# A change to a kernel

A Trainium2 kernel in raw Bass. Each change is traced through the code before it is run; then its result is given, and at the end why.

## The inputs

From the reference program:

~~~python
D_MODEL = 1024
BATCH = 1
SEQ = 128
DEPTH = 4
DEC_BATCH = 1
DEC_SEQ = 256
PAST_LEN = 128
GRID_W = 64
N_MIXERS = 3
N_ATTN_LAYERS = (DEPTH + 2) // 3
N_POOL_LAYERS = (DEPTH + 1) // 3
N_RET_LAYERS = DEPTH // 3
HEAD_DIM = 128
N_HEADS = D_MODEL // HEAD_DIM
N_KV_HEADS = 2
Q_BLOCK = 128
ROPE_THETA = 10000.0
POOL_WINDOWS = (2, 4, 8, 16)
POOL_GROUP = D_MODEL // 4
RET_HEADS = 8
RET_DK = D_MODEL // RET_HEADS
RET_DV = 2 * RET_DK
RET_CHUNK = 128
N_GROUPS = 4
EXPERTS_PER_GROUP = 4
N_EXPERTS = N_GROUPS * EXPERTS_PER_GROUP
D_EXPERT = 256
TOP_K_IN_GROUP = 2
EPS = 1e-6
kernel_name = 'hybrid_diffusion_trunk_step'
~~~

The reference program's inputs, by name, type and shape:

~~~text
x_prompt: float32 [1, 128, 1024]
x_sample: float32 [1, 256, 1024]
cache_k: float32 [1, 2, 128, 2, 128]
cache_v: float32 [1, 2, 128, 2, 128]
state_ret: float32 [1, 1, 2, 8, 128, 256]
c: float32 [1, 1024]
c_ctx: float32 [1024]
norm1: float32 [4, 1024]
norm2: float32 [4, 1024]
w_ada: float32 [4, 1024, 6144]
b_ada: float32 [4, 6144]
attn_w_qkv: float32 [2, 1024, 1536]
attn_q_norm: float32 [2, 128]
attn_k_norm: float32 [2, 128]
attn_w_o: float32 [2, 1024, 1024]
pool_w: float32 [1, 4, 256, 256]
pool_scale: float32 [1, 1024]
ret_w_in: float32 [1, 1024, 6144]
ret_decay_logit: float32 [1, 2, 8]
ret_norm: float32 [1, 2048]
ret_w_out: float32 [1, 2048, 1024]
moe_w_router_g: float32 [4, 1024, 4]
moe_b_router_g: float32 [4, 4]
moe_w_router_e: float32 [4, 1024, 16]
moe_b_router_e: float32 [4, 16]
moe_w_gate: float32 [4, 16, 1024, 256]
moe_w_up: float32 [4, 16, 1024, 256]
moe_w_down: float32 [4, 16, 256, 1024]
norm_f: float32 [1024]
~~~

## The kernel

This version passes the check below. Parts that the changes do not touch are left out, as marked.

~~~python
from contextlib import ExitStack
import numpy as np
D = 1024
KD = D // 128
SEQ, DEC, PAST = 128, 256, 128
TILES = (SEQ + DEC) // 128
T = TILES * 128
COND = (0, 1, 1)
DEPTH = 4
HEADS, KV, HD = 8, 2, 128
NQKV = (HEADS + 2 * KV) * HD
NQK = HEADS + KV
RH, RK, RV = 8, 128, 256
GROUPS, PER = 4, 4
EXPERTS = GROUPS * PER
FE = 256
CAP = 64
SLOTS = 2 * CAP
PAIRS = EXPERTS // 2
SUB = 32
ROWS = PAIRS + 1
# ... lines 22 to 29 left out
WIDE_P = 6 * D // WIDE
WINDOWS = (2, 4, 8, 16)
REACH = max(WINDOWS) // 2
RING = 6
DUOS = PAIRS // 2
PIECES = KD // 2
SPAN = 128 + REACH
def shape_constants():
    p = np.arange(128, dtype=np.float32)
    ident = np.eye(128, dtype=np.float32)
# ... lines 40 to 53 left out
    base = np.concatenate([ident, tri, iota, sel, tie, caps, halfpow, quad, steps, lower, first, np.broadcast_to(numbers, (128, UNITS)),
# ... lines 55 to 74 left out
    return {"k_base": base, "k_ret": ret, "k_rope": rope,
            "k_pool": np.ascontiguousarray(np.stack(pool, axis=1)).astype(np.float32)}
def expert_layouts(inputs):
    both = np.stack([np.asarray(inputs["moe_w_" + n]) for n in ("gate", "up")], axis=2)
    both = both.reshape(DEPTH, EXPERTS, 2, 2, KD // 2, 128, FE).transpose(3, 0, 1, 5, 4, 2, 6)
    down = np.asarray(inputs["moe_w_down"]).reshape(DEPTH, EXPERTS, 2, 128, 2, D // 2).transpose(0, 1, 3, 4, 2, 5)
    return {"gate_up_halves": np.ascontiguousarray(both).reshape(2, DEPTH, EXPERTS, 128, KD * FE),
            "down_rows": np.ascontiguousarray(down).reshape(DEPTH, EXPERTS, 128, 2 * D)}
# ... lines 83 to 85 left out
def build_trunk(nc, A, O, depth=DEPTH):
# ... lines 87 to 91 left out
    PE, V, S, G = nc.tensor, nc.vector, nc.scalar, nc.gpsimd
    size = lambda shape: 4 * int(np.prod(shape))
    top = [-(-nc.sbuf_base // 64) * 64]
    def place(name, shape, dt=F, at=None):
        off = top[0] if at is None else at
        if at is None:
            top[0] = off + -(-size(shape) // 32) * 32
        return nc.alloc_sbuf_tensor_at(name, [128] + list(shape), dt, offset=off), off + -(-size(shape) // 32) * 32
    def keep(name, shape, dt=F):
        return place(name, shape, dt)[0]
    x = keep("x", [TILES, D])
    ring_at = top[0]
    panel = [keep(f"panel{i}", [KD, 512]) for i in range(4)]
    gu_ring = [place(f"gate_up_weights{i}", [2, KD // 2, 2, FE], at=ring_at + i * size([KD, 512]))[0] for i in range(4)]
    dn_at = top[0]
    dn_ring = [keep(f"down_weights{i}", [2, 2, D // 2]) for i in range(4)]
    dn2_at = dn_at + 2 * size([2, D])
    ada_ring = panel[2:4] + [place("ada_panel_third", [KD, 512], at=dn_at)[0]]
    gate_at = top[0]
    gate_bc = keep("mixer_gate", [2, D])
# ... lines 112 to 132 left out
    moe_gate = keep("moe_gate", [2, D])
    Pm = keep("P", [TILES, 2 * SLOTS], R)
# ... lines 135 to 139 left out
    def region(*items, start=base):
        out, at = [], start
        for name, shape, *dt in items:
            t, at = place(name, shape, *(dt or [F]), at=at)
            out.append(t)
        assert at <= nc.sbuf_usable_end, (at, nc.sbuf_usable_end)
        return out, at
    (xs_in, hT), mix0 = region(("x_scaled_in", [TILES, D]), ("hT", [KD, T]))
    (xs_mid,), _ = region(("x_scaled_mid", [TILES, D]), start=mix0 + size([NQKV]))
    def x_scaled(n, t):
        return xs_in[:, t, :] if n % 2 == 0 else xs_mid[:, t, :]
    (qkv, kT, ckv, rope), att0 = region(
        ("qkv", [TILES, NQKV]), ("kT", [KV, 512]), ("cache_rows", [2, KV * HD]), ("rope_tab", [2, 256]),
        start=mix0)
    (gqk, stat), _ = region(("qk_gain", [2, HD]), ("attn_stat", [96]), start=small_at)
    (rope_late, gqk_late), _ = region(("rope_tab_late", [2, 256]), ("qk_gain_late", [2, HD]), start=mix0 + 2 * size([TILES, D]))
    (prob, probT, ropet_late), dn_end = region(("prob", [2, 896]), ("probT", [2, 896]), ("rope_t_late", [4 * HD]), start=dn2_at)
    assert dn_end <= dn2_at + 2 * size([2, D])
    (first_qkv,), dn_end = region(("first_qkv_panel", [KD, 512]), start=dn2_at)
    assert dn_end <= dn2_at + 2 * size([2, D])
    (sqv, ropet), _ = region(("qk_sq", [NQK * HD]), ("rope_t", [NQK * HD]), start=dn2_at)
    (oT, qT), _ = region(("oT", [HEADS, T]), ("qT", [HEADS, T]))
    (row_sums,), _ = region(("row_sums", [2, 2, WIDE]), start=base + size([HEADS, T]))
    ones_strip = vecs[:, 0, 0:63]
    (pool_m,), _ = region(("pool_table", [4, 2 * SPAN]), start=mix0 + 2 * size([TILES, D]))
    (yTo, rMT), dn_end = region(("yT_odd", [RH, T]), ("ret_mask", [RH, 128]), start=dn2_at)
    assert dn_end <= dn2_at + 2 * size([2, D])
    (rqT, rkT), tmp_end = region(("ret_qT", [T]), ("ret_kT", [T]), start=tmp_at)
    assert tmp_end <= tmp_at + size([2, 512])
    (rqkv, rg, rkd, rqf, rqb, rST, rs0, rs1, rso, rof, kret), _ = region(
# ... lines 170 to 172 left out
        ("ret_o", [TILES, RV]), ("k_ret_sb", [6 * 128 + 2]), start=mix0)
    (rsm,), _ = region(("ret_small", [192]), start=small_at)
    rq, rk, rv = rqkv[:, :, 0:RK], rqkv[:, :, RK:2 * RK], rqkv[:, :, 2 * RK:512]
    (rnorm, rdf, rdb), dn_end = region(("ret_gain", [RH, RV]), ("ret_dec_f", [RH, 128]), ("ret_dec_b", [RH, 128]),
                                       start=dn_at)
    assert dn_end <= dn_at + 2 * size([2, D])
    (yTe,), _ = region(("yT_even", [RH, T]))
    (ybuf, ue, rank_u, share_u, weighted), y_end = region(("y_rows", [2, D]), ("unit_expert_hot", [UNITS, EXPERTS]),
                                                ("unit_rank", [TILES, UNITS]), ("unit_share", [TILES, UNITS]),
# ... lines 182 to 187 stand in the diff
    assert early_end <= tmp_at + size([2, 512])
    gdiff = moe_gate[:, 1, :]
    uprod = lpart[:, 0:UNITS * EXPERTS].rearrange("p (u e) -> p u e", e=EXPERTS)
    (ring,), hg_end = region(("hT_gathered", [RING, 2, 2 * SLOTS]))
    assert hg_end <= base + size([TILES, D])
    blocks = ring[:].rearrange("p (b s) c n -> p b (s c n)", b=3)
    hgt, hg_alone, more_table = ybuf[:, 1, :], gate_bc[:, 1, :].rearrange("p (k s) -> p k s", k=KD), gate_bc[:, 1, 0:T]
    (ofin,), _ = region(("y_final", [TILES, D]), start=mix0)
    y_rows = nc.dram_tensor("y_by_slot", (EXPERTS * CAP + 128, D), F, kind="Internal").ap()
    gate_rows = nc.dram_tensor("gate_rows", (2, 2, D), F, kind="Internal").ap()
    tmp_row = tmp[:].rearrange("p a n -> p (a n)")
    ytok = [tmp_row, ybuf[:, 1, :], blocks[:, 0, :], blocks[:, 1, :], tmp_row, blocks[:, 2, :]]
    ident, tri, iota = kb[:, 0:128], kb[:, 128:256], kb[:, 256:384]
    sel = kb[:, 384:386]
    tie = kb[:, 386:390]
    at = 390
    caps, at = kb[:, at:at + QUADS - 1], at + QUADS - 1
    hpow, quad, at = kb[:, at:at + 32], kb[:, at + 32:at + 64], at + 64
    steps, at = kb[:, at:at + STEPS], at + STEPS
    lower, at = kb[:, at:at + EXPERTS * EXPERTS].rearrange("p (a b) -> p a b", a=EXPERTS), at + EXPERTS * EXPERTS
    unit_first, unit_number, at = kb[:, at:at + UNITS], kb[:, at + UNITS:at + 2 * UNITS], at + 2 * UNITS
    slot0, past0, at = kb[:, at:at + EXPERTS], kb[:, at + EXPERTS:at + 2 * EXPERTS], at + 2 * EXPERTS
    in_cap, in_sub = kb[:, at:at + 1], kb[:, at + 1:at + 2]
    biasT = vT[:, 96:288]
    ps = [nc.alloc_psum_tensor(f"bank{i}", [128, 512], F) for i in range(8)]
    sems = {}
    def sem(name):
        if name not in sems:
            sems[name] = nc.alloc_semaphore(name)
        return sems[name]
# ... lines 218 to 260 left out
    ada_w = A["w_ada"].rearrange("l (k p) n -> l p k n", p=128)
    qkv_w = A["attn_w_qkv"].rearrange("l (k p) n -> l p k n", p=128)
    wo_w = A["attn_w_o"].rearrange("l (k p) n -> l p k n", p=128)
    rin_w = A["ret_w_in"].rearrange("l (k p) n -> l p k n", p=128)
    rout_w = A["ret_w_out"].rearrange("l (k p) n -> l p k n", p=128)
    gu_w, dn_w = A["gate_up_halves"], A["down_rows"]
# ... lines 267 to 298 left out
    def load_panel(sp, s, src_of, i=0, per=0):
        dst = panel[s % 2]
        parts = src_of(dst)
        for n, (d, a) in enumerate(parts):
            sp.dma_start(d, a).then_inc(sem(f"panel_landed{s % 2}"), 48 - 16 * (len(parts) - 1) if n == 0 else 16)
    LATE_PARTS = (0, 2, 1)
# ... lines 305 to 307 left out
    def panel_source(kind, l, i):
        a = l // 3
        if kind == "ada":
            if l < 3:
                return lambda d: [(d[:, KD // 2 * half:KD // 2 * (half + 1), :],
                                   A["ada_panels"][l, i, half].rearrange("p (k n) -> p k n", n=WIDE)) for half in range(2)]
            return lambda d: [(d[:, :, 0:ADA_N], ada_w[l, :, :, ds(i * ADA_N, ADA_N)])]
        if kind == "attn" and not isinstance(i, int) or kind == "attn" and i < 3:
            part = LATE_PARTS[i] if l else i
            return lambda d: [(d[:, :, :], qkv_w[a, :, :, part * 512:(part + 1) * 512])]
        if kind == "attn":
            return lambda d: [(d[:, :, :], wo_w[a, :, :, (i - 3) * 512:(i - 2) * 512])]
        if kind == "pool":
            pw = A["pool_w"][a].rearrange("g (c p) n -> p (g c) n", p=128)
# ... lines 322 to 334 left out
    P_count = lambda l, g: (DUOS + 1) * l + g + 1
    piece_count = lambda l, g, c: PIECES * (DUOS + 1) * l + PIECES * g + c + 1
    half_count = lambda l, g, c: PIECES // 2 * (DUOS + 1) * l + PIECES // 2 * g + c // 2 + 1
    pieces_in = lambda q: (q // 2 + 1, 2 * (q % 2))
    piece_slots = lambda g: SLOTS if g == DUOS else 2 * SLOTS
    def piece_place(g, c):
        if g == DUOS:
            return ring[:, RING - 2 + c // 2, :, c % 2 * SLOTS:(c % 2 + 1) * SLOTS]
        return ring[:, (PIECES * g + c) % RING]
    def slot_free(eng, l, g, c):
        s = PIECES * g + c
        if g == DUOS:
            eng.wait_ge(sem("row_gateup"), ROWS * l + 2 * (g - 1))
        elif s >= RING:
            eng.wait_ge(sem("row_gateup"), ROWS * l + 2 * ((s - RING) // PIECES) + 2)
    rows_of = lambda l, q: PAIRS // 2 * l + q // 2
# ... lines 351 to 357 left out
    def load_second_row(sp, l, before):
        ks = KD // 4
        w = gu_w[0][l, 5].rearrange("p (k a f) -> p k a f", a=2, f=FE)
        for part, (free, n, landed, by) in enumerate((("row_quarter", l + 1, "quarter_landed", 16), ("row_gateup_half", before, "gu00_landed", 32))):
            sp.wait_ge(sem(free), n)
            sp.dma_start(gu_ring[GU_OF[0][1]][:, 0, ks * part:ks * part + ks], w[:, ks * part:ks * part + ks]).then_inc(sem(landed), by)
# ... lines 364 to 374 left out
    def load_row(sp, l, q, e0, e1, ready=(None, None)):
        for half in range(2):
            for s, e in enumerate((e0, e1)):
# ... lines 378 to 380 left out
    def load_row_down(sp, l, q, e0, e1):
        for s, e in enumerate((e0, e1)):
            load_down(sp, l, e, DN_OF[q % 2][s], f"dn{q % 2}_landed")
    def load_rest(sp, l, n):
        before = ROWS * l + PAIRS - 1
        experts = [sp.value_load(unit_ids[0:1, l, i:i + 1], min_val=0, max_val=EXPERTS - 1) for i in range(n)]
        for half in range(2):
            sp.wait_ge(sem(("row_gateup_half", "row_gateup")[half]), before)
            for i, e in enumerate(experts):
# ... lines 390 to 392 left out
        for i, e in enumerate(experts):
# ... lines 394 to 396 left out
    def _(sp):
# ... lines 398 to 413 left out
        def load_first_half(sp, f, l, half):
# ... lines 415 to 417 left out
            for n, (d, a) in enumerate(parts):
                sp.dma_start(d[:, ks, :], a[:, ks, :]).then_inc(sem(name), 48 - 16 * (len(parts) - 1) if n == 0 else 16)
        def load_gates(l):
            sp.wait_ge(sem("gate_rows_stored"), 16 * (l - 1))
            for into, v, name in ((gate_bc, 0, "mixer_gate_landed"), (moe_gate, 1, "moe_gate_landed")):
                sp.dma_start(into[:], gate_rows[v:v + 1].broadcast_to([128, 2, D])).then_inc(sem(name), 16)
# ... lines 424 to 429 left out
        sp.dma_start(vecs[0:96, 0, :], A["vectors"]).then_inc(sem("const_landed"), 16)
        sp.dma_start(vecs[0:96, 1:3, :], A["b_ada"].rearrange("l (c n) -> (l c) n", n=128)
                     .rearrange("(a r) n -> r a n", a=2)).then_inc(sem("const_landed"), 16)
        sp.dma_start(kb[:], A["k_base"]).then_inc(sem("const_landed"), 16)
        sp.dma_start(x[:, 0, :], A["x_prompt"][0]).then_inc(sem("x_landed"), 16)
        sp.dma_start(x[:, 1:3, :], A["x_sample"][0].rearrange("(a p) n -> p a n", p=128)).then_inc(sem("x_landed"), 16)
# ... lines 436 to 622 left out
        at = 30 - 2 * (idx - lo)
# ... lines 624 to 885 left out
    def pe_pool_turn(pe, l, t):
# ... lines 887 to 890 left out
        for half, scaled in enumerate(("xs_dve", "xs_act")):
            pe.wait_ge(sem(scaled), TILES * n + t + 1)
            for k in range(4 * half, 4 * half + 4):
                lhs, g = xs[:, k * 128:(k + 1) * 128], k // 2
                if t == 0:
                    for lo, at in ((0, 0), (64, SPAN + REACH + 64)):
                        last = PE.matmul(ps[half][:, k % 4 * 128 + lo:k % 4 * 128 + lo + 64], lhs, pool_m[:, g, at:at + 64],
# ... lines 898 to 900 left out
                elif t == 1:
                    PE.matmul(ps[POOL_BANKS[g]][:, k % 2 * DEC:k % 2 * DEC + SPAN], lhs, pool_m[:, g, 0:SPAN],
                              start=k % 2 == 0, stop=False)
                else:
                    for lo, hi in ((0, 2 * REACH), (2 * REACH, SPAN)):
                        last = PE.matmul(ps[POOL_BANKS[g]][:, k % 2 * DEC + DEC - SPAN + lo:k % 2 * DEC + DEC - SPAN + hi], lhs,
                                         pool_m[:, g, SPAN + lo:SPAN + hi], start=False, stop=k % 2 == 1 and hi == SPAN)
                    if k % 2 == 1:
                        last.then_inc(sem("hT_ps"), 1)
    def pe_pool(pe, l):
        f, n = first_panel["mix", l], 2 * l
        pe.wait_ge(sem("table_landed"), 16)
# ... lines 913 to 918 left out
        for i, bank in enumerate((0, 1, 4)):
# ... lines 920 to 945 left out
    def pe_retention(pe, l):
# ... lines 947 to 977 left out
        def mix(h):
            atleast(pe, "ret_in_sb", 3 * h + 3)
            atleast(pe, "ret_yT_sb", 2 * h)
            for t in range(TILES):
                PE.transpose(ps[5][:, t * 128:(t + 1) * 128], rq[:, t, :], ident)
            for t in range(TILES):
                last = PE.transpose(ps[6][:, t * 128:(t + 1) * 128], rk[:, t, :], ident)
# ... lines 985 to 991 left out
            for n, t in enumerate((0, 0, 1, 2)):
# ... lines 993 to 1006 left out
        def turn_y(h):
            pe.wait_ge(sem("ret_y"), h + 1)
            for c in range(2):
                for t in range(TILES):
                    last = PE.transpose(ps[6 - c][:, t * 128:(t + 1) * 128], rof[:, t, c * 128:(c + 1) * 128], ident)
                last.then_inc(sem("ret_yT_ps"), 1)
        project_qkv(0, True)
        PE.matmul(ada_pile.rearrange("p (k w) -> p k w", k=KD), ident, cond[:, :, 0:ADA_H // KD], start=True, stop=False)
# ... lines 1015 to 1022 left out
        def output(half, part):
            s = f + 2 * RH + 2 * half + part
            panel_landed(pe, s)
            for t in range(TILES):
                if (half, part, t) == (1, 1, 2):
                    pe_turn(pe, 2 * l + 1, 0)
                for k in range(8):
                    src = (yTe, yTo)[k % 2]
                    last = PE.matmul(ps[3 * half + t][:], src[:, 4 * part + k // 2, t * 128:(t + 1) * 128],
                                     panel[s % 2][:, k, :], start=part == 0 and k == 0,
                                     stop=part == 1 and k == 7)
                if part == 1:
                    last.then_inc(sem("proj_done"), 1)
            if part == 0:
# ... lines 1037 to 1049 left out
    def pe_route(pe, l):
# ... lines 1051 to 1073 left out
        def tokens(t):
            for half in range(2):
                for k in range(4):
                    last = PE.transpose(ps[2 * t + half][:, k * 128:(k + 1) * 128],
                                        hT[:, 4 * half + k, t * 128:(t + 1) * 128], ident)
# ... lines 1079 to 1097 left out
    def pe_gather(pe, half, signal):
        for t in range(TILES):
            for n, part in enumerate((hhi, hlo)):
                last = PE.matmul(ps[half][:], Pm[:, t, 0:SLOTS], part[:, t, half * 512:half * 512 + 512],
                                 start=t == 0 and n == 0, stop=t == TILES - 1 and n == 1)
        last.then_inc(sem(signal), 1)
    def pe_gathered_T(half):
        for k in range(4):
            at = half * 512 + k * 128
            last = PE.transpose(ps[half][:, k * 128:(k + 1) * 128], hgt[:, at:at + 128], ident)
        return last
    def pe_first_piece(pe, l):
        pe.wait_ge(sem("h_hi"), 2 * TILES * (l + 1))
        if l:
            pe.wait_ge(sem("row_hg_act"), half_count(l, 0, 0) - 1)
        for n, part in enumerate((hhi, hlo)):
            for t in range(TILES):
# ... lines 1115 to 1118 left out
                else:
                    pe.wait_ge(sem("row_P"), P_count(l, 0))
                for kk in range(2):
                    last = PE.matmul(ps[0][:, 2 * SLOTS * kk:2 * SLOTS * (kk + 1)], part[:, t, kk * 128:(kk + 1) * 128], Pm[:, t, :],
                                     start=t + n + kk == 0, stop=t * n * kk == TILES - 1)
        last.then_inc(sem("row_gather"), 1)
    def pe_piece(pe, l, g, c):
        if c == 0:
            pe.wait_ge(sem("row_P"), P_count(l, g))
# ... lines 1128 to 1131 left out
        if l or g or c > 1:
            pe.wait_ge(sem(("row_hg_act", "row_hg_dve")[c % 2]), half_count(l, g, c) - 1)
        table = Pm[:, :, SLOTS:2 * SLOTS] if g == DUOS else Pm[:]
        wide = piece_slots(g)
        for kk in range(2):
            at = (2 * c + kk) * 128
            for n, part in enumerate((hhi, hlo)):
                for t in range(TILES):
                    if g == 0 and n and kk == 0:
                        pe.wait_ge(sem("h_lo"), 2 * TILES * l + TILES * (c // 2) + t + 1)
# ... lines 1142 to 1147 stand in the diff
    def pe_gateup(pe, hT_of, k, tiles, early=False):
        width = 128 // len(tiles)
        for s, w in enumerate(tiles):
            last = PE.matmul(ps[2][width * s:width * s + width, :], hT_of(k)[:, width * s:width * s + width],
                             early_half[:, k] if early and s == 0 and k < KD // 2 else gu_ring[w][:, 2 * k // KD, k % (KD // 2)],
                             start=k == 0, stop=k == KD - 1)
        return last
    def pe_act_T(pe, signal):
        for c in range(2):
            last = PE.transpose(ps[3][:, c * 128:c * 128 + 128], act[:, c * 128:(c + 1) * 128], ident)
        last.then_inc(sem(signal), 1)
    def pe_down(pe, half, tiles):
        width = 128 // len(tiles)
        for c in range(2):
            for s, w in enumerate(tiles):
# ... lines 1163 to 1165 left out
    def pe_table_T():
        for t in range(TILES):
            last = PE.transpose(ps[4][:, t * 128:(t + 1) * 128], weighted[:, t, :], ident)
# ... lines 1169 to 1174 left out
                PE.matmul(ps[2 * t + half][:], table[:, t * 128:(t + 1) * 128], y[:, half * 512:half * 512 + 512],
                          start=True, stop=True).then_inc(sem(signal), 1)
    def pe_row(pe, l, q, passes):
        n, m = ROWS * l + q, rows_of(l, q) + 1
        last_row = q == PAIRS
        gu_tiles, dn_tiles = ((2, 3, 0, 1), (0, 1, 2, 3)) if last_row else (GU_OF[q % 2], DN_OF[q % 2])
# ... lines 1181 to 1187 stand in the diff
                    pe.wait_ge(sem(f"rest_gu{2 * k // KD}_landed"), 32 * (l + 1))
                elif q == 2 and k == 0:
                    pe.wait_ge(sem("early_landed"), 16 * (l + 1))
                    pe.wait_ge(sem("quarter_landed"), 16 * (l + 1))
                else:
# ... lines 1193 to 1196 left out
                pe.wait_ge(sem("gu00_landed"), 32 * m)
            last = pe_gateup(pe, lambda k: row_hT(q, k), k, gu_tiles, q == 2)
            if q == 0 and k == KD // 4 - 1:
                last.then_inc(sem("row_quarter"), 1)
            if k == KD // 2 - 1:
# ... lines 1202 to 1208 stand in the diff
            pe_table_T().then_inc(sem("unit_PT"), 1)
        if last_row:
            if 1 <= l < depth - 1:
                pe.wait_ge(sem("mods_ready"), l + 4)
                for i in range(4):
                    v = (2, 5)[i // 2]
                    last = PE.transpose(ps[5][0:KD, i * 128:(i + 1) * 128], mods[:, v * KD:(v + 1) * KD, i % 2], ident)
                last.then_inc(sem("vectors_ps"), 1)
            pe.wait_ge(sem("units_known"), l + 1)
            passes.append(pe.value_load(extra[0:1, 2 * l + 1:2 * l + 2], min_val=0, max_val=QUADS - 1))
        pe.wait_ge(sem("row_act"), n + 1)
# ... lines 1220 to 1226 stand in the diff
            pe.wait_ge(sem("rest_dn_landed"), 32 * (l + 1))
        elif q == 2:
            pe.wait_ge(sem("down_half_landed"), 32 * (l + 1))
        else:
            pe.wait_ge(sem(f"dn{q % 2}_landed"), 32 * m)
# ... lines 1232 to 1267 left out
    def _(pe):
        pe.wait_ge(sem("const_landed"), 48)
        for a in range(3):
            last = PE.transpose(ps[0][:, a * 96:(a + 1) * 96], vecs[0:96, a, :], ident[0:96, 0:96])
# ... lines 1272 to 1279 left out
        for l in range(depth):
# ... lines 1281 to 1286 left out
            for c in range(1, PIECES):
# ... lines 1288 to 1296 left out
        for half in range(2):
            for q in range(4):
                last = PE.matmul(ps[6 + half][:, q * 128:(q + 1) * 128],
                                 vT[:, 72 + 4 * half + q:73 + 4 * half + q].broadcast_to([128, 128]), ident,
# ... lines 1301 to 1307 left out
    def _(dve):
# ... lines 1309 to 1346 left out
        def mean_square_low(n, t):
            dve.wait_ge(sem("ssq"), squares(n, t, True))
            step(V.tensor_scalar(msq[:, 4 + t:5 + t], ssq[:, 4 + t:5 + t], 1.0 / D, EPS, ALU.mult, ALU.add))
        def mean_square(n, t):
            dve.wait_ge(sem("ssq"), squares(n, t))
            if n % 2:
                V.scalar_tensor_tensor(msq[:, t:t + 1], ssq[:, t:t + 1], 1.0 / D, msq[:, 4 + t:5 + t], ALU.mult, ALU.add)\
                    .then_inc(sem("msq"), 1)
                return
            V.tensor_scalar(msq[:, t:t + 1], ssq[:, t:t + 1], 1.0 / D, EPS, ALU.mult, ALU.add).then_inc(sem("msq"), 1)
# ... lines 1357 to 1429 left out
        def attention(l):
# ... lines 1431 to 1435 left out
            for i, (h0, h1) in enumerate(((0, 4), (4, 8), (8, NQK))):
# ... lines 1437 to 1617 left out
        def retention(l):
            decay_tables()
            dve.wait_ge(sem("table_landed"), 32)
# ... lines 1621 to 1634 left out
            with dve.Fori(0, RH) as h:
# ... lines 1636 to 1645 left out
                for n, (t, d) in enumerate(((0, 0), (0, 1), (1, 0), (2, 1))):
# ... lines 1647 to 1802 left out
        def prompts(l):
# ... lines 1804 to 1807 left out
            for i in range(2):
                o = slice(CAP * i, CAP * i + CAP)
                V.tensor_tensor(latent[o, 0:PAIRS], in_cap[o, :].broadcast_to([CAP, PAIRS]),
                                prompt[o, :].rearrange("p (r i) -> p i r", i=2)[:, i, :], ALU.is_ge)
            step(V.tensor_tensor(gdiff, moe_gate[:, 1, :], moe_gate[:, 0, :], ALU.subtract))
        def unit_prompts():
# ... lines 1814 to 1817 left out
            for i in range(4):
                o = slice(SUB * i, SUB * i + SUB)
                last = V.tensor_tensor(latent[o, PAIRS:ROWS], in_sub[o, :], bound[o, i:i + 1], ALU.is_ge)
            step(last)
        def low_part(l, half, t):
            o = slice(half * 512, half * 512 + 512)
            dve.wait_ge(sem("h_hi"), 2 * (TILES * l + t) + half + 1)
            V.tensor_tensor(hlo[:, t, o], ps[2 * t + half][:], hhi[:, t, o].bitcast(F), ALU.subtract).then_inc(sem("h_lo"), 1)
# ... lines 1826 to 1842 left out
        def token_slots(l):
# ... lines 1844 to 1859 left out
            for i, oh in enumerate((oh1, oh2)):
# ... lines 1861 to 1876 left out
        def weigh(at, u, signal):
            split = lambda a: a.rearrange("p t (u c) -> p t u c", u=4)
            V.tensor_tensor(split(weighted[:]), split(Pm[:, :, at:at + SLOTS].bitcast(F)), share_u[:, :, u].unsqueeze(3).broadcast_to([128, TILES, 4, SUB]), ALU.mult)\
                .then_inc(sem(signal), 1)
        def place(into, table, u, units_n, signal, from_n=0, slots=SLOTS, by_tile=None):
            width = slots // units_n
            for t in range(TILES):
                last = V.tensor_tensor(into[:, t, :].rearrange("p (s c) -> p s c", s=units_n),
# ... lines 1885 to 1890 left out
        def row_place(l, g):
            dve.wait_ge(sem("row_gather"), piece_count(l, g - 1, PIECES - 1))
            if g < DUOS:
                place(Pm, rankm, 4 * g, 4, "row_P", 0, 2 * SLOTS)
            else:
# ... lines 1896 to 1902 stand in the diff
            if q in (2, 4, 6):
                row_place(l, q // 2 + 1)
            if q == PAIRS - 1:
                weigh(SLOTS, slice(0, 4), "unit_weights")
            dve.wait_ge(sem("row_silu"), n + 1)
# ... lines 1908 to 1919 left out
        def last_row(l):
            n = ROWS * l + PAIRS
            dve.wait_ge(sem("row_y"), 2 * n)
            step(V.scalar_tensor_tensor(grow[:], gdiff, latent[:, PAIRS:ROWS], moe_gate[:, 0, :], ALU.mult, ALU.add))
# ... lines 1924 to 1944 left out
        def more(n, p):
            bound = rt[:, 428:428 + UNITS]
            atleast(dve, "o_gather", 2 * n)
            place(Pm[:, :, 0:SLOTS], rank_u, 4 + 4 * p, 4, "o_P")
# ... lines 1949 to 2038 left out
        for l in range(depth):
# ... lines 2040 to 2056 left out
            place(Pm, rt[:, 192:240].rearrange("p (t e) -> p t e", t=TILES), 0, 4, "row_P", 1, 2 * SLOTS, "first_P")
# ... lines 2058 to 2068 left out
            for q in range(ROWS):
                if q < PAIRS:
                    row(l, q)
                else:
                    passes.append(dve.value_load(extra[0:1, 2 * l + 1:2 * l + 2], min_val=0, max_val=QUADS - 1))
                    last_row(l)
# ... lines 2075 to 2085 left out
                elif q == PAIRS - 1 and l + 1 < depth:
# ... lines 2087 to 2091 left out
    def _(act_e):
        e = act_e
        def square(n, t):
# ... lines 2095 to 2108 left out
            o = slice(512 if n % 2 else 0, D)
            into = hgt if n and n % 2 == 0 and t == 0 else x_scaled(n, t)
            S.activation(into[:, o], x[:, t, o], ACT.Square, accum_out=ssq[:, t:t + 1]).then_inc(sem("ssq"), 1)
# ... lines 2112 to 2118 left out
        def scale_high(n, t):
            e.wait_ge(sem("rstd"), TILES * n + t + 1)
            S.activation(x_scaled(n, t)[:, 512:1024], x[:, t, 512:1024], ACT.Copy, scale=rstd[:, t:t + 1])\
# ... lines 2122 to 2132 left out
        def norm(l, sub):
# ... lines 2134 to 2140 left out
            for what, t in order.split():
# ... lines 2142 to 2150 left out
                elif what == "k":
                    e.dma_start(kret[:], A["k_ret"]).then_inc(sem("ret_const"), 16)
                    e.dma_start(rsm[:, 0:16], A["ret_decay_logit"].rearrange("l a h -> l (a h)").broadcast_to([128, 16])).then_inc(sem("ret_const"), 16)
                elif what == "p":
                    e.wait_ge(sem("logit_parts_ps"), TILES * l + t + 1)
                    S.activation(lpart[:, t * 128:(t + 1) * 128], ps[2 * t + 1][:, 0:128], ACT.Copy)\
                        .then_inc(sem("logit_parts"), 1)
                elif what == "u":
                    e.wait_ge(sem("hT_ps"), 2 * TILES * n + 2)
                    for k in range(4, KD):
                        last = S.activation(hT_out(k, 0), ps[1][:, (k - 4) * 128:(k - 3) * 128], ACT.Copy, scale=mod_col(1, k, 0))
                    last.then_inc(sem("hT_act"), 1)
                elif what == "v":
                    e.wait_ge(sem("hT_ps"), 2 * TILES * n + 3 + t)
                    for k in range(2 * t, 2 * t + 2):
                        last = S.activation(hT[:, k, SEQ:T], ps[POOL_BANKS[t]][:, k % 2 * DEC:k % 2 * DEC + DEC], ACT.Copy,
# ... lines 2167 to 2179 left out
        def gate_half(done, into, i, bank):
            e.wait_ge(sem("gate_ps"), done + 1)
            S.activation(into[:, i // 2, i % 2 * 512:i % 2 * 512 + 512], ps[bank][:], ACT.Copy).then_inc(sem("gate_bc"), 1)
        def pile_copy():
            e.wait_ge(sem("ada_product"), STATIC_ADA + RH)
            e.wait_ge(sem("gate_rows_stored"), 16)
            S.activation(mpan[:, 0:ADA_H], ada_pile, ACT.Copy).then_inc(sem("ada_evac"), 1)
        def stack_copy(i):
            e.wait_ge(sem("ada_product"), STACKS[i][1])
            atleast(e, "ada_col", i)
            S.activation(mpan[:], ps[7][:], ACT.Copy).then_inc(sem("ada_evac"), 1)
        def attention(l):
            a = l // 3
            e.dma_start(ckv[:, 0, :], A["cache_k"][0, a].rearrange("s h d -> s (h d)")).then_inc(sem("cache_landed"), 16)
            e.dma_start(ckv[:, 1, :], A["cache_v"][0, a].rearrange("s h d -> s (h d)")).then_inc(sem("cache_landed"), 16)
            e.dma_start(gqk[:, 0, :], A["attn_q_norm"][a:a + 1, :].broadcast_to([128, HD])).then_inc(sem("attn_landed"), 16)
            e.dma_start(gqk[:, 1, :], A["attn_k_norm"][a:a + 1, :].broadcast_to([128, HD])).then_inc(sem("attn_landed"), 16)
            e.dma_start(rope[:], A["k_rope"]).then_inc(sem("attn_landed"), 32)
            def panel_rows(i):
                for t in range(TILES):
                    e.wait_ge(sem("proj_done"), prj_base[l] + 3 * i + t + 1)
                    S.activation(qkv[:, t, i * 512:(i + 1) * 512], ps[QKV_BANKS[i][t]][:], ACT.Copy).then_inc(sem("qkv_sb"), 1)
# ... lines 2202 to 2209 left out
            for h in range(NQK):
# ... lines 2211 to 2215 left out
                if h < HEADS:
                    S.activation(qT[:, h, :], b[:, 0:T], ACT.Copy).then_inc(sem("qkT_sb"), 1)
                else:
                    S.activation(kT[:, h - HEADS, 0:128], b[:, 0:128], ACT.Copy)
                    S.activation(kT[:, h - HEADS, 128:256], b[:, 384:512], ACT.Copy)
                    S.activation(kT[:, h - HEADS, 256:512], b[:, 128:384], ACT.Copy).then_inc(sem("qkT_sb"), 1)
# ... lines 2222 to 2225 left out
            def soft(h):
# ... lines 2227 to 2231 left out
                for u, (src, lo, hi) in enumerate(units):
# ... lines 2233 to 2235 left out
            def probs_T(h):
# ... lines 2237 to 2240 left out
                S.activation(probT[:, h % 2, 0:512], ps[4][:], ACT.Copy).then_inc(sem("probT_sb"), 1)
                e.wait_ge(sem("probT_ps"), 2 * n + 2)
                S.activation(probT[:, h % 2, 512:896], ps[5][:, 0:384], ACT.Copy).then_inc(sem("probT_sb"), 1)
# ... lines 2244 to 2246 left out
            for h in range(HEADS):
# ... lines 2248 to 2252 left out
                S.activation(oT[:, h, :], ps[6][:, 0:T], ACT.Copy).then_inc(sem("oT_sb"), 1)
                if l == 0 and h == 5:
                    stack_copy(3)
        def late_tables():
            a = (depth - 1) // 3
            e.dma_start(gqk_late[:, 0, :], A["attn_q_norm"][a:a + 1, :].broadcast_to([128, HD])).then_inc(sem("attn_landed"), 16)
            e.dma_start(gqk_late[:, 1, :], A["attn_k_norm"][a:a + 1, :].broadcast_to([128, HD])).then_inc(sem("attn_landed"), 16)
            e.dma_start(rope_late[:], A["k_rope"]).then_inc(sem("attn_landed"), 32)
        def late_attention(l):
            a = l // 3
            e.dma_start(ckv[:, 0, :], A["cache_k"][0, a].rearrange("s h d -> s (h d)")).then_inc(sem("cache_landed"), 16)
            e.dma_start(ckv[:, 1, :], A["cache_v"][0, a].rearrange("s h d -> s (h d)")).then_inc(sem("cache_landed"), 16)
            def panel_rows(i, j):
                o, t = LATE_PARTS[i] * 512, LATE_TILES[i][j]
                e.wait_ge(sem("proj_done"), prj_base[l] + 3 * i + j + 1)
                S.activation(qkv[:, t, o:o + 512], ps[LATE_BANKS[i][j]][:], ACT.Copy).then_inc(sem("qkv_sb"), 1)
            def queries(h, place, bank):
                e.wait_ge(sem("qkT_ps"), NQK * a + place)
                S.activation(late_qT(h), ps[bank][:, 0:T], ACT.Copy).then_inc(sem("qkT_sb"), 1)
            def keys(g, place):
                b = ps[g]
                e.wait_ge(sem("qkT_ps"), NQK * a + place)
                S.activation(kT[:, g, 0:128], b[:, 0:128], ACT.Copy)
                S.activation(kT[:, g, 128:256], b[:, 384:512], ACT.Copy)
                S.activation(kT[:, g, 256:512], b[:, 128:384], ACT.Copy).then_inc(sem("qkT_sb"), 1)
            def soft(h):
# ... lines 2279 to 2283 left out
                for u, (src, lo, hi) in enumerate(units):
# ... lines 2285 to 2287 left out
            def probs_T(h):
# ... lines 2289 to 2292 left out
                S.activation(probT[:, h % 2, 0:512], ps[4][:], ACT.Copy).then_inc(sem("probT_sb"), 1)
                e.wait_ge(sem("probT_ps"), 2 * n + 2)
                S.activation(probT[:, h % 2, 512:896], ps[5][:, 0:384], ACT.Copy).then_inc(sem("probT_sb"), 1)
            def output_T(h):
                e.wait_ge(sem("oT_ps"), HEADS * a + h + 1)
                S.activation(oT[:, h, :], ps[6][:, 0:T], ACT.Copy).then_inc(sem("oT_sb"), 1)
# ... lines 2299 to 2325 left out
        def retention(l):
            e.dma_start(rnorm[:].rearrange("p h v -> p (h v)"), A["ret_norm"].broadcast_to([128, RH * RV])).then_inc(sem("table_landed"), 16)
# ... lines 2328 to 2341 left out
            st_in, st_out = A["state_ret"], O["new_state_ret"]
            e.wait_ge(sem("mask_done"), RH)
            with e.Fori(0, RH) as h:
# ... lines 2345 to 2347 left out
                for t in (0, 2):
                    S.activation(rqkv[:, t, :], ps[t][:], ACT.Copy).then_inc(sem("ret_in_sb"), 1)
# ... lines 2350 to 2352 left out
                S.activation(rkT[:], ps[6][:, 0:T], ACT.Copy).then_inc(sem("ret_T_sb"), 1)
                e.wait_ge(sem("ret_U_ps"), h + 1)
                atleast(e, "state_stored", 16 * h)
                S.activation(rso[:], ps[5][:].rearrange("p (a v) -> p a v", a=2), ACT.Copy).then_inc(sem("ret_state_out"), 1)
# ... lines 2357 to 2360 left out
                for c in range(2):
                    e.wait_ge(sem("ret_yT_ps"), 2 * h + c + 1)
                    S.activation((yTe, yTo)[c][:, ds(h, 1), :].rearrange("p o t -> p (o t)"), ps[6 - c][:, 0:T], ACT.Copy)\
                        .then_inc(sem("ret_yT_sb"), 1)
            pile_copy()
        def route(l):
            if l % 3 == 2:
                atleast(e, "state_stored", 16 * RH)
            for m in range(2 * TILES):
                t, half = divmod(m, 2)
                e.wait_ge(sem("h_tokens"), 2 * TILES * l + m + 1)
                S.activation(hhi[:, t, half * 512:half * 512 + 512], ps[m][:], ACT.Copy).then_inc(sem("h_hi"), 1)
            S.preload_act_table(ACT.Exp)
        def gate_shares(l):
            e.wait_ge(sem("route_exp_in"), l + 1)
            S.activation(rt[:, 385:400], rt[:, 370:385], ACT.Exp).then_inc(sem("route_exp"), 1)
# ... lines 2377 to 2383 stand in the diff
            e.wait_ge(sem("row_gateup"), n + 1)
            if n:
                e.wait_ge(sem("row_act"), n)
            S.activation(silu[:], ps[2][:, 0:FE], ACT.Silu).then_inc(sem("row_silu"), 1)
            if q < PAIRS:
# ... lines 2389 to 2391 left out
                e.wait_ge(sem("row_down"), 2 * n)
            S.activation(actT[:], ps[3][:, 0:256].rearrange("p (c s) -> p c s", c=2), ACT.Copy).then_inc(sem("row_actT_sb"), 1)
            if q == PAIRS - 1:
                e.wait_ge(sem("unit_PT"), l + 1)
                S.activation(lpart[:], ps[4][:, 0:T], ACT.Copy).then_inc(sem("unit_PT_sb"), 1)
# ... lines 2397 to 2402 stand in the diff
                if 1 <= l < depth - 1:
                    e.wait_ge(sem("vT_sb"), l + 1)
                    e.dma_start(gate_rows.rearrange("v c (k f) -> k (v c) f", f=128), mpan[0:KD, :].rearrange("p (g f) -> p g f", f=128))\
                        .then_inc(sem("gate_rows_stored"), 16)
                return
            e.wait_ge(sem("row_y"), 2 * n + 2)
            e.dma_start(y_rows[SLOTS * q:SLOTS * q + SLOTS, :], ybuf[:, par, :]).then_inc(sem(f"y_stored{par}"), 16)
        def more(n, p):
            atleast(e, "o_gather", 2 * n + 2)
            S.activation(hgt[:, 0:512], ps[0][:], ACT.Copy)
            S.activation(hgt[:, 512:1024], ps[1][:], ACT.Copy).then_inc(sem("o_copied"), 1)
            atleast(e, "o_hT", n + 1)
            S.activation(hg_alone[:, 0:4, :], ps[0][:].rearrange("p (k s) -> p k s", k=4), ACT.Copy)
            S.activation(hg_alone[:, 4:8, :], ps[1][:].rearrange("p (k s) -> p k s", k=4), ACT.Copy).then_inc(sem("o_copied"), 1)
# ... lines 2417 to 2419 left out
            S.activation(actT[:], ps[3][:, 0:256].rearrange("p (c s) -> p c s", c=2), ACT.Copy).then_inc(sem("o_copied"), 1)
            atleast(e, "o_PT", n + 1)
            S.activation(more_table, ps[4][:, 0:T], ACT.Copy).then_inc(sem("o_copied"), 1)
# ... lines 2423 to 2432 left out
        e.dma_start(router[:], A["router"]).then_inc(sem("router_landed"), 16)
        passes = []
        for l in range(depth):
            norm(l, 0)
            if l == 0:
                attention(l)
            elif l == 3:
                late_attention(l)
            elif l == 2:
                retention(l)
            if l == 0:
                e.dma_start(pool_m[:], A["k_pool"]).then_inc(sem("table_landed"), 16)
            norm(l, 1)
            route(l)
# ... lines 2447 to 2454 stand in the diff
        square(2 * depth, 0)
        for a in range(2):
            e.wait_ge(sem(f"y_gathered{4 + a}"), 16 * depth)
            S.activation(ytok[4 + a], ytok[4 + a], ACT.Copy, scale=rt[:, 405 + 3 * a:406 + 3 * a]).then_inc(sem("y_scaled"), 1)
        square(2 * depth, 1)
        square(2 * depth, 2)
    @block.gpsimd
    def _(pool):
# ... lines 2463 to 2493 left out
        for l in range(depth):
# ... lines 2495 to 2497 left out
            if l == 3:
                by_tile = lambda at, h0, h1, t: stat[:, at:at + 30].rearrange("p (h t) -> p h t", t=TILES)[:, h0:h1, t]
                for i, (h0, h1) in enumerate(LATE_HEADS):
                    for j, t in enumerate(LATE_TILES[i]):
# ... lines 2502 to 2504 left out
            elif l % 3 == 0:
                for i, (h0, h1) in enumerate(((0, 4), (4, 8))):
# ... lines 2507 to 2534 left out
_OUTS = {"y_prompt": (1, SEQ, D), "y_sample": (1, DEC, D), "new_cache_k": (1, 2, SEQ, KV, HD),
         "new_cache_v": (1, 2, SEQ, KV, HD), "new_state_ret": (1, 1, 2, RH, RK, RV)}
def kernel(**inputs):
# ... lines 2538 to 2545 left out
    for n, at, wide in (("g", 0, GROUPS), ("e", GROUPS, EXPERTS)):
        weights[..., at:at + wide] = np.asarray(inputs["moe_w_router_" + n]).reshape(DEPTH, KD, 128, wide).transpose(2, 0, 1, 3)
    bias = np.concatenate([np.asarray(inputs["moe_b_router_" + n]) for n in ("g", "e")], axis=1).reshape(1, -1)
    arrays["router"] = np.concatenate([weights.reshape(128, -1), np.broadcast_to(bias, (128, bias.size))], axis=1).astype(np.float32)
# ... lines 2550 to 2552 left out
    feeds, A, O = {}, {}, {}
    for n, a in arrays.items():
        feeds["in_" + n] = a
        A[n] = nc.dram_tensor("in_" + n, a.shape, mybir.dt.from_np(a.dtype), kind="ExternalInput").ap()
    for n, shape in _OUTS.items():
        O[n] = nc.dram_tensor("out_" + n, shape, mybir.dt.float32, kind="ExternalOutput").ap()
    build_trunk(nc, A, O)
    r = run(nc, [feeds], core_ids=[0])
    return tuple(r.results[0]["out_" + n] for n in _OUTS)
~~~

## The check

Each version is built for the chip and then run in the instruction-level simulator with its race detector on. The run must end, and the outputs must be finite and agree with the reference within bounds. A version can fail by a data race, a semaphore race, a deadlock, NaN or inf, wrong values, a read of memory that it has not written, or a refusal by the build. The simulator fills memory that was never written with NaN and refuses most reads of bytes that still belong to an earlier tile.

## Change 1, to the kernel above

~~~diff
--- before.py
+++ after.py
@@ -182,6 +182,7 @@
                                                 ("weighted_table", [TILES, SLOTS]), start=base + size([TILES, D]))
     assert y_end <= mix0
     (hlo, hhi), _ = region(("h_lo", [TILES, D], R), ("h_hi", [TILES, D], R), start=mix0)
+    (unit_rows,), _ = region(("unit_rows", [D]), start=mix0 + 2 * size([TILES, D]))
     (silu, act, actT), small_end = region(("silu", [FE]), ("act", [FE]), ("actT", [2, SLOTS]), start=small_at)
     assert small_end <= small_at + size([3 * FE])
     (grow, early_half), early_end = region(("gate_of_slot", [D]), ("early_half", [KD // 2, 2, FE]), start=gate_at)
@@ -1142,6 +1143,23 @@
                     last = PE.matmul(ps[c % 2][:, kk * wide:(kk + 1) * wide], part[:, t, at:at + 128], table[:, t, :],
                                      start=t == 0 and n == 0, stop=t == TILES - 1 and n == 1)
         last.then_inc(sem("row_gather"), 1)
+    def pe_unit_piece(pe, l, c):
+        if c == 0:
+            pe.wait_ge(sem("row_P"), P_count(l, DUOS))
+        pe.wait_ge(sem(("row_hg_act", "row_hg_dve")[c % 2]), half_count(l, DUOS, c) - 1)
+        if c < 2:
+            for t in range(TILES):
+                for n, part in enumerate((hhi, hlo)):
+                    last = PE.matmul(ps[c][:], Pm[:, t, SLOTS:2 * SLOTS], part[:, t, c * 512:c * 512 + 512],
+                                     start=t + n == 0, stop=t + n == TILES)
+        else:
+            for k in range(4):
+                at = (c - 2) * 512 + k * 128
+                last = PE.transpose(ps[c - 2][:, k * 128:(k + 1) * 128], unit_rows[:, at:at + 128], ident)
+        last.then_inc(sem("row_gather"), 1)
+    def unit_half(c):
+        into = ring[:, RING - 2 + c % 2].rearrange("p k (c s) -> p c k s", c=2)
+        return into, ps[c % 2][:].rearrange("p (c k s) -> p c k s", c=2, k=2)
     def row_hT(q, k):
         g, r = (DUOS, 0) if q == PAIRS else divmod(q, 2)
         return piece_place(g, k // 2)[:, k % 2, r * SLOTS:(r + 1) * SLOTS]
@@ -1181,7 +1199,9 @@
         if n:
             pe.wait_ge(sem("row_act"), n)
         for k in range(KD):
-            if q % 2 == 0 and k % 2 == 0:
+            if last_row and k % (KD // 2) == 0:
+                pe.wait_ge(sem(("row_hg_act", "row_hg_dve")[2 * k // KD]), half_count(l, DUOS, 2 + 2 * k // KD))
+            elif q % 2 == 0 and k % 2 == 0 and not last_row:
                 pe.wait_ge(sem(("row_hg_act", "row_hg_dve")[k // 2 % 2]), half_count(l, q // 2, k // 2))
             if k % (KD // 2) == 0:
                 if last_row:
@@ -1202,7 +1222,9 @@
                 last.then_inc(sem("row_gateup_half"), 1)
         last.then_inc(sem("row_gateup"), 1)
         g, c = pieces_in(q)
-        if q < PAIRS:
+        if g == DUOS:
+            pe_unit_piece(pe, l, c)
+        elif q < PAIRS:
             pe_piece(pe, l, g, c)
         if q == PAIRS - 1:
             pe.wait_ge(sem("unit_weights"), l + 1)
@@ -1220,7 +1242,9 @@
         if n:
             pe.wait_ge(sem("row_actT_sb"), n)
         pe_act_T(pe, "row_actT")
-        if q < PAIRS:
+        if g == DUOS:
+            pe_unit_piece(pe, l, c + 1)
+        elif q < PAIRS:
             pe_piece(pe, l, g, c + 1)
         pe.wait_ge(sem("row_actT_sb"), n + 1)
         if last_row:
@@ -1896,7 +1920,13 @@
                 place(Pm[:, :, SLOTS:2 * SLOTS], rank_u, 0, 4, "row_P")
         def piece_out(l, g, c):
             dve.wait_ge(sem("row_gather"), piece_count(l, g, c))
+            if g == DUOS and c < 2:
+                V.tensor_copy(unit_rows[:, 512:1024], ps[1][:]).then_inc(sem("row_hg_dve"), 1)
+                return
             slot_free(dve, l, g, c)
+            if g == DUOS:
+                V.tensor_copy(*unit_half(c)).then_inc(sem("row_hg_dve"), 1)
+                return
             V.tensor_copy(piece_place(g, c), ps[1][:, 0:2 * piece_slots(g)].rearrange("p (k n) -> p k n", k=2)).then_inc(sem("row_hg_dve"), 1)
         def row(l, q):
             n = ROWS * l + q
@@ -2377,7 +2407,13 @@
             S.preload_act_table(ACT.Silu)
         def piece_out(l, g, c):
             e.wait_ge(sem("row_gather"), piece_count(l, g, c))
+            if g == DUOS and c < 2:
+                S.activation(unit_rows[:, 0:512], ps[0][:], ACT.Copy).then_inc(sem("row_hg_act"), 1)
+                return
             slot_free(e, l, g, c)
+            if g == DUOS:
+                S.activation(*unit_half(c), ACT.Copy).then_inc(sem("row_hg_act"), 1)
+                return
             S.activation(piece_place(g, c), ps[0][:, 0:2 * piece_slots(g)].rearrange("p (k n) -> p k n", k=2), ACT.Copy).then_inc(sem("row_hg_act"), 1)
         def row(l, q, passes):
             n, par = ROWS * l + q, q % 2
@@ -2397,6 +2433,9 @@
             elif q == PAIRS and 1 <= l < depth - 1:
                 e.wait_ge(sem("vectors_ps"), l + 1)
                 S.activation(mpan[0:KD, :], ps[5][0:KD, :], ACT.Copy).then_inc(sem("vT_sb"), 1)
+            if q == PAIRS and l == 2:
+                e.wait_ge(sem("row_gather"), piece_count(l, DUOS, PIECES - 1))
+                late_tables()
             if q == PAIRS:
                 e.wait_ge(sem("units_known"), l + 1)
                 passes.append(e.value_load(extra[0:1, 2 * l + 1:2 * l + 2], min_val=0, max_val=QUADS - 1))
@@ -2447,8 +2486,6 @@
             piece_out(l, 0, 0)
             piece_out(l, 0, 2)
             gate_shares(l)
-            if l == 2:
-                late_tables()
             for q in range(ROWS):
                 row(l, q, passes)
             more_quads(e, more, passes, l)
~~~

### Trace

1. The hunks in order.
   - A new view `unit_rows`, [D] fp32, at `mix0 + 2 * size([TILES, D])`.
   - New `pe_unit_piece`: banks 0 and 1, `Pm` columns 128 to 255, `hhi`/`hlo`, `unit_rows`, semaphores `row_P`, `row_hg_act`, `row_hg_dve`, `row_gather`. New `unit_half`: `ring` slots 4 and 5.
   - `pe_row`: the last row waits at k = 0 and k = 4 only.
   - `pe_row`: calls to `pe_unit_piece` for `g == DUOS`, in two places.
   - Vector `piece_out`: c < 2 copies bank 1 to `unit_rows[:, 512:1024]`; c >= 2 uses `unit_half`.
   - Scalar `piece_out`: the same for bank 0 and `unit_rows[:, 0:512]`.
   - `late_tables()` moves from before the rows of l = 2 to its row 8, behind a `row_gather` wait.

2. Which rows call the new function? `pieces_in(q) = (q // 2 + 1, 2 * (q % 2))`: q = 6 gives (4, 0), q = 7 gives (4, 2), q = 8 gives (5, 0). So `g == DUOS` holds in rows 6 and 7 only; row 6 does c = 0 and 1, row 7 does c = 2 and 3. Each increments `row_gather` once, so the total stays 20 per layer, and `piece_count(l, 4, 3)` = 20l + 20 agrees.

3. Is the gather accumulated properly? For c = 0, `start=t + n == 0` is true only at t = 0, n = 0, and `stop=t + n == TILES` only at t = 2, n = 1. The output is [128, 512] fp32, one full bank. The operands are the R-typed `Pm` and parts, as in `pe_gather`. Earlier groups filled 2 * 256 columns, so the whole bank was already theirs. The accumulation is sound.

4. Are banks 0 and 1 free at each rewrite? `half_count(l, 4, c)` = 10l + 9 + c // 2. For c = 0 and 1 the wait is 10l + 8, the last copies of group 3. For c = 2 it is `row_hg_act` >= 10l + 9, the copy of bank 0 into `unit_rows[:, 0:512]`; c = 3 waits `row_hg_dve` >= 10l + 9, the other half. The transposes read columns 0 to 511 for c = 2 and 512 to 1023 for c = 3. Each reads exactly the half its wait covers, and that half came from the same bank. RAW and WAR both close.

5. Does the transposed layout match the reader? Bank 0 holds k = 0..3 at k * 128. `unit_half(2)` maps ps index (c', k', s) at (2c' + k') * 128 to `ring` slot 4, row k', column c' * 128 + s. `row_hT(8, k)` reads `piece_place(4, k // 2)`, slot 4 + k // 4, column half (k // 2) % 2, row k % 2. For k = 3: c' = 1, k' = 1, source 384. For k = 4 to 7, bank 1 and slot 5 agree. Layout is right.

6. Are ring slots 4 and 5 free? They last held group 2's pieces c = 2, 3 (s = 10, 11), read by rows 4 and 5. `slot_free` for DUOS waits `row_gateup` >= 9l + 6, after row 5. It still stands before the c >= 2 copies. For row 8, k = 0 waits `row_hg_act` >= 10l + 10 and k = 4 waits `row_hg_dve` >= 10l + 10, which are the copies of c = 2 and c = 3. Every k has its data.

7. Could the new order block? The waits in `pe_unit_piece` have the values `pe_piece` had for g = 4, and the copies keep one increment each, five per engine per layer. No cycle appears in the printed lines; the call lines of `piece_out` inside `row` are left out.

8. Who else owns the bytes of `unit_rows`? `size([TILES, D])` is 12288, so it spans mix0 + 24576 to mix0 + 28672. `hlo` and `hhi` end at mix0 + 24576, with no overlap. `rope_late` and `gqk_late` start at the same place, 2048 + 1024 bytes, which explains the moved `late_tables()`. `pool_m` also does: `start=mix0 + 2 * size([TILES, D])`, shape [4, 272], 4352 bytes.

9. Is the moved load safe? In l = 2, row 8, the Scalar queue waits `row_gather` >= piece_count(2, 4, 3) = 60, met by the last transpose of c = 3. Matmuls complete in program order, so c = 2 has read too. The table DMAs then follow both reads. Layer 3 uses them before its own `unit_rows` copies. This neighbour was handled.

10. Is `pool_m` dead when `unit_rows` is written? The Scalar engine runs `if l == 0: e.dma_start(pool_m[:], A["k_pool"]).then_inc(sem("table_landed"), 16)` before `norm(l, 1)` and `route(l)` of layer 0. Its reader is `pe_pool` in layer 1, which begins `pe.wait_ge(sem("table_landed"), 16)`. The value 16 is that one load; retention's 32 adds `rnorm`. So the table must live through layer 0's expert rows. In layer 0 row 6 the Scalar copy writes bytes 0 to 2047 and the Vector copy bytes 2048 to 4095 of the same range. Of 4352 bytes, 4096 are overwritten.

11. Is the DMA into `pool_m` ordered with those copies? Scalar issued it, but the Trainium skill's DMA page says only the full completion semaphore shows that the data has landed; queue order does not. The copies wait for `row_gather`, which follows `row_P`, `row_hg_*` and `h_hi` chains. None of the printed links waits on `table_landed` in layer 0; the printed waits are `pe_pool` (16) and Vector retention (32), both later. So the load and both `unit_rows` copies write the same bytes with nothing in the printed lines ordering them. Lines left out in `norm` and `route` cannot be checked.

12. What follows if the load lands first? Layer 1's pool matmuls read `pool_m[:, g, ...]` filled with gathered token rows in place of band weights. The values are finite and wrong on every schedule. If the load lands late, it overwrites `unit_rows` before the transposes. Neither order is right.

13. Weighing. Counts, banks, layout and the late tables hold. The fault is the pool table under `unit_rows`. The overlapping writes occur in layer 0 row 6, while the corrupted values, if the load lands first, appear only in layer 1 and its outputs. With the race detector on, the forecast is a data race between the `pool_m` load and the copies into `unit_rows`; wrong values are the next likeliest, if an unseen wait orders the load.

Verdict before the run: it fails with a data race (chance of passing: 3 in 100).

### Result

The version read memory that it had not written, or went out of bounds.

~~~text
RuntimeError: Attempt to read data for sbuf tensor pool_table_107 (id: 64) accessed memory that's potentially conflicting with
  - unit_rows_135 (line 99, 
~~~

## Trying a fix

Step 10 found this fault, and step 12 its reader: the message's pool_table_107 is `pool_m`, unit_rows_135 is `unit_rows`, whose 4096 bytes cover the 4352-byte table. The message is cut after "line 99". The load belongs behind layer 0's last `unit_rows` read.

~~~diff
--- before.py
+++ after.py
@@ -2434,7 +2434,10 @@
                 e.wait_ge(sem("vectors_ps"), l + 1)
                 S.activation(mpan[0:KD, :], ps[5][0:KD, :], ACT.Copy).then_inc(sem("vT_sb"), 1)
-            if q == PAIRS and l == 2:
+            if q == PAIRS and l in (0, 2):
                 e.wait_ge(sem("row_gather"), piece_count(l, DUOS, PIECES - 1))
-                late_tables()
+                if l == 0:
+                    e.dma_start(pool_m[:], A["k_pool"]).then_inc(sem("table_landed"), 16)
+                else:
+                    late_tables()
             if q == PAIRS:
                 e.wait_ge(sem("units_known"), l + 1)
@@ -2480,6 +2483,4 @@
             elif l == 2:
                 retention(l)
-            if l == 0:
-                e.dma_start(pool_m[:], A["k_pool"]).then_inc(sem("table_landed"), 16)
             norm(l, 1)
             route(l)
~~~

The wait for `row_gather` >= 20 puts the table load after both layer 0 transposes of `unit_rows`, and `pe_pool` still waits for 16. Layer 1 overwrites the table only after its pool matmuls. The semaphore keeps one load of 16, and row 8 cannot block, since its gate-up already needs those pieces. The remaining risk is a later fault in layers 1 to 3, likely among left-out owners of the range. Chance of passing: 85 in 100.

The patched version passed the check.

The pass confirms the patched order in the simulator; the version was not run on a chip. The patch cures the fault and keeps the change whole, but gives up the overlap of the `k_pool` load with layer 0's routing and expert rows 0 to 7. "whose 4096 bytes cover the 4352-byte table" is false: 4096 bytes leave the table's last 256 uncovered. The risk stated in the forecast rests on left-out lines, and so does its sentence on layer 1, since the calls that put `pe_pool` before that layer's expert rows are not printed.

## Why change 1 failed

The deciding rule is the check's refusal of a read of bytes that belong to another tensor; the message applies it to a read of `pool_m` where `unit_rows` was written last. Before change 1 no `unit_rows` copies existed to write over the table between its early load and layer 1's pool matmuls. A chip would be harmed as well: with the load landed first, those matmuls would multiply by token rows (not run).

The trace in hindsight. Steps 8, 10 and 12 reached the real cause; the ranking in step 13 chose the wrong first report. Step 11 turned "None of the printed links waits on `table_landed` in layer 0" into a race, while admitting that lines of `norm` and `route` could not be checked. The run reported no race at the layer 0 writes and stopped at a later read. Which unprinted wait orders the load is not shown.

Step 12 already held the fault that does not depend on that, but called the outcome "finite and wrong" and never applied the check's own words, that the simulator "refuses most reads of bytes that still belong to an earlier tile". Two `region` names at one start, last written under one and read under the other, meet that rule in most reads before any value is compared.

In the patched version the load follows the last read of `unit_rows` in layer 0, so the order that step 11 doubted is supplied too. The counts 20, 10l + 9, 9l + 6 and 60 recount correctly. Step 7's "five per engine per layer" does not: `half_count` advances by 10 per layer, two copies per engine for each of five groups, so each engine makes ten. The slip does not affect the verdict. Step 12's "Neither order is right" also leaves out a load that lands after the last transpose of `unit_rows`, which would leave both the rows and the table intact.

To carry over. When a new view is placed over bytes that other tensors use, list every tensor that overlaps any of them and whose data must survive from a write to a later read. If the new view is written in between, forecast the simulator's refusal of that read ahead of a race that rests only on waits not printed.
